# A change to a kernel

A Trainium2 kernel in raw Bass. Each change is traced through the code before it is run; then its result is given, and at the end why.

## The inputs

From the reference program:

~~~python
D_MODEL = 1024
BATCH = 1
SEQ = 256
DEPTH = 1
D_MIX = D_MODEL
RWKV_WIDTH = D_MIX // 2
RWKV_HEAD_DIM = 64
RWKV_HEADS = RWKV_WIDTH // RWKV_HEAD_DIM
DECAY_LORA = 64
ICLR_LORA = 64
GATE_LORA = 128
GLA_V_WIDTH = D_MIX - RWKV_WIDTH
GLA_HEADS = 4
GLA_DV = GLA_V_WIDTH // GLA_HEADS
GLA_DK = GLA_DV // 2
GLA_K_WIDTH = GLA_HEADS * GLA_DK
GLA_GATE_LORA = 16
GLA_TAU = 16.0
GLA_CHUNK = 16
N_GROUPS = 4
EXPERTS_PER_GROUP = 8
N_EXPERTS = N_GROUPS * EXPERTS_PER_GROUP
TOP_K = 2
D_EXPERT = 512
MOE_BLOCK = 128
RMS_EPS = 1e-6
RWKV_GN_EPS = 64e-5
RWKV_SPLITS = (RWKV_WIDTH, RWKV_WIDTH, RWKV_WIDTH, DECAY_LORA, DECAY_LORA, ICLR_LORA, ICLR_LORA, GATE_LORA)
GLA_SPLITS = (GLA_K_WIDTH, GLA_K_WIDTH, GLA_V_WIDTH, GLA_GATE_LORA, GLA_GATE_LORA, GLA_V_WIDTH)
RWKV_COLS = sum(RWKV_SPLITS)
D_IN_PROJ = RWKV_COLS + sum(GLA_SPLITS)
DEPTH_2 = 2
GRID_W = 64
CTX_LEN = 256
HEAD_DIM = 64
A_HEADS = 8
A_KV_HEADS = 2
A_GROUP = A_HEADS // A_KV_HEADS
B_HEADS = 4
C_GROUPS = 4
def setup_inputs(seed=0):
    out = dict(first_inputs(seed))
    for name, value in second_inputs(seed + 1).items():
        if name != "x":
            out[name + "_2"] = value
    return out
def setup_inputs(seed=0):
    import zlib
    import numpy as np
    out = dict(_drawn_inputs(seed))
    spreads = {}
    factors = {'rw_w2_f': 2.878,
     'rw_w2_b': 5.372,
     'rw_a0_b': 3.223,
     'rw_k_k': 2.775,
     'rw_ln_b': 8.0,
     'moe_b_coarse': 5.755,
     'moe_b_fine': 4.007,
     'norm_g_2': 2.901,
     'qk_g_2': 8.0,
     'diff_lam_2': 5.869,
     'diff_subln_g_2': 6.459}
    for name, (base, spread) in spreads.items():
        noise = np.random.default_rng([zlib.crc32(name.encode()), seed]).standard_normal(out[name].shape)
        drawn = base * np.exp(spread * noise) if base else spread * noise
        out[name] = jnp.asarray(drawn.astype(out[name].dtype))
    for name, factor in factors.items():
        out[name] = (out[name] * factor).astype(out[name].dtype)
    return out
~~~

## The kernel

This version passes the check below. Parts that the changes do not touch are left out, as marked.

~~~python
from contextlib import ExitStack
import math
import numpy as np
import concourse.bass as bass
from concourse import mybir
F32 = mybir.dt.float32
F32R = mybir.dt.float32r
BF16 = mybir.dt.bfloat16
U16 = mybir.dt.uint16
I32 = mybir.dt.int32
ACT = mybir.ActivationFunctionType
ALU = mybir.AluOpType
AX_X = mybir.AxisListType.X
P = 128
D = 1024
KT = D // P
# ... lines 17 to 20 left out
HD = 64
# ... lines 22 to 33 left out
RCOL = 64
# ... lines 35 to 41 left out
N_ADA = 2 * NMOD * D // FB
S_WOUT = S_ADA + N_ADA
S_MOE = S_WOUT + 4
CAP = 32
# ... lines 46 to 79 left out
D_WOUT = D_MERGE + 18
D_FFN1 = D_WOUT + 4
D_LAYER = D_FFN1 + 3 * B_FFN
N_DRAM = DRAM_LAYER + 2 * D_LAYER
N_ATT = 33
# ... lines 85 to 91 stand in the diff
MASKC = [("mask4", 1024), ("level", 1792), ("reset", 1024)]
ADA_G = 16
N_ADG = -(-N_ADA // ADA_G)
ADA_TURN = 3
ADA_PREP, ADA_MAT, ADA_GLA, ADA_GMAT = 12, 1, 16, 8
# ... lines 97 to 102 left out
def build(nc, slabs, xT, ctxT, small, mixp, attc, keepc, maskc, out):
# ... lines 104 to 106 left out
    CK, NCK = places(KEEPC)
    CM, NCM = places(MASKC)
    ctx = ExitStack()
    with ctx:
# ... lines 111 to 118 left out
        mods = sb("mods", 288)
        xt_ = sb("xt", KT * T2)
        ht_at = -(-nc.sbuf_base // 32) * 32
        ht_ = sb("ht", KT * T2)
        ac_at = -(-nc.sbuf_base // 32) * 32
# ... lines 124 to 129 stand in the diff
        def over(name, base, first, n):
            return nc.alloc_sbuf_tensor_at(name, [P, n], F32R, offset=base + 4 * first)
        def v3_(t, a):
            return t[:, :].rearrange("p (a b) -> p a b", a=a)
# ... lines 134 to 150 left out
        AMODC = wk[:, 18048:18056]
# ... lines 152 to 155 left out
        bank = [ctx.enter_context(nc.psum_tensor(f"bank{i}", [P, 512], F32)) for i in range(8)]
# ... lines 157 to 163 left out
        HT = v3(ht_, 0, KT, T2)
        H1 = XT[:, :, TX:T2]
        AC = v3(ac_, 0, KT, T2)
        MOD = v4(mods, 0, 2, 72, 2)
        IDENT = keep[:, CK["ident"][0]:CK["ident"][0] + P]
        O1024 = keep[:, CK["o1024"][0]:CK["o1024"][0] + P]
        O128 = keep[:, CK["o128"][0]:CK["o128"][0] + P]
        BO64 = keep[:, CK["bo64"][0]:CK["bo64"][0] + P]
        ROT = keep[:, CK["rot"][0]:CK["rot"][0] + P]
        def pc(name, i=0, n=1):
            o = SM[name][0] + i
            return par[:, o:o + n]
        def b3(b, a=None):
            return bank[b][:, :].rearrange("p (a b) -> p a b", a=a)
# ... lines 178 to 189 left out
        W_VT = W_KH + 1024
# ... lines 191 to 207 left out
        EYE = ht_[:, 2560:2560 + HD]
        HALF = [slice(HD * r, HD * (r + 1)) for r in range(2)]
# ... lines 210 to 226 left out
        OT = v3(wk, W_VT, 4, TX)
# ... lines 228 to 231 left out
        CEN, SQM, RSM, TB = (v3(ac_, 1024 * i, 4, TX) for i in range(4))
        MIX = v3(ht_, 0, 8, TX)
        SIL = v3(ht_, 2048, 4, TX)
        RSG = v3(ht_, 3072, 4, TX)
# ... lines 236 to 240 left out
        COMB = v3(rs, 0, 2, NE)
        XG = [v4(wk, 2048 * i, KT, GB, CAP) for i in range(2)]
        NST = P // CAP
        DS = D // NST
        htk = over("htk", ht_at, 0, 4096)
        HTK = [v3(htk, 2048 * i, 2, D) for i in range(2)]
# ... lines 247 to 256 left out
        PB = v3(rs, 64, 2, GB * NGR)
        RH = v4(rs, 160, 2, GB * NGR, 2)
        OVE = rs[:, 352:352 + NOVF].bitcast(I32)
        OVN = rs[:, 368:369].bitcast(I32)
# ... lines 261 to 307 left out
        AMOD = v3(tiny, 16, 8, 2)
        GMOD = v3(tiny, 32, 8, 2)
        NM = tiny[:, 48:52]
        RSUM = tiny[:, 52:56]
# ... lines 312 to 323 left out
        def sem(name):
            return sems[name]
        for name in (
            "consts xin ctxin attin sq ss sd hs hn xr slab_used proj projc shifted lin lora sig vtr vtrc cpre exps "
            "prep kk kks kk2 kkq kkd ktr ktrc mat matc w1 w1c sa sac yb ybc stp stc "
            "gu_ gu2 gln gpre gexp gprep gtr gtrc gmat gmatc gst gstc go goc ym ymc ysq yv yvd ybon ybc2 yg gsq gss "
            "gssd gsil mixr wo silc adm adr adt modc lam lamd lame lg rout2 gg uu sl fm fh av dd ad whi wlo hh hl "
# ... lines 331 to 335 left out
                sems[f"{name}{g}"] = ctx.enter_context(nc.semaphore(f"s_{name}{g}"))
        reused = {"csq": ("w1", 4), "css": ("ktr", 2), "csd": ("ktrc", 2), "chs": ("w1c", 4), "chn": ("sa", 4),
                  "chh": ("sac", 4), "chl": ("yb", 4), "cgg": ("ybc", 4), "cuu": ("lora", 4), "csl": ("sig", 2),
                  "cfm": ("cpre", 2), "cfh": ("exps", 2), "cav": ("prep", 2), "cdd": ("stp", 2), "cad": ("stc", 2), "rx": ("kk", 1), "rxe": ("kks", 1), "posd": ("kkq", 1),
                  "s4": ("ao0", 24), "st": ("ao1", 24), "gi": ("x10", 28), "xe": ("x11", 28), "tki": ("tb0", 24),
# ... lines 341 to 347 stand in the diff
            return reused[name][1] + n
        ld = [ctx.enter_context(nc.semaphore(f"s_slab{i}")) for i in range(NSLOT + NXTRA)]
        cld = [ctx.enter_context(nc.semaphore(f"s_unit{i}")) for i in range(2)]
        def slot(n):
            if n < S_MOE:
# ... lines 353 to 383 left out
        for which in range(1, 5):
# ... lines 385 to 403 left out
        PARTS = [(slice(0, GB), slice(0, GB)), (slice(NLEAD + PERIOD, NB, PERIOD), slice(GB, NLEAD + NPER))]
        PARTS += [(slice(NLEAD + i, NB, PERIOD), slice(NLEAD + NPER * k, NLEAD + NPER * (k + 1)))
# ... lines 406 to 453 left out
        def att_slab(l, i):
# ... lines 455 to 459 left out
            h, part = divmod(i - 11, 3)
            return s + merge_half(h) + (0, 2, 1)[part]
        def att_whi(l, i):
# ... lines 463 to 468 left out
            h, part = divmod(i - 11, 3)
# ... lines 470 to 540 left out
        def _(pool):
# ... lines 542 to 552 left out
            for u in range(4):
                d = u // 2
                for lv in range(6):
                    for g in range(2):
# ... lines 557 to 562 left out
                        for r in HALF:
                            ins = pool.tensor_tensor(AO[g][r], MT[r, 4 * g:4 * g + 4, r],
                                                     LEVEL[r, d, lv:lv + 1, r].to_broadcast([HD, 4, HD]), ALU.mult)
# ... lines 566 to 591 left out
            def add_squares(n, T):
                for j in range(1, 3 if n == 4 else 6):
                    pool.wait_ge(sem("sq"), KT * n + j + 1)
                    if j > 1:
                        pool.wait_ge(sem("sacc"), count("sacc", added(n - 1) + j - 1))
                    pool.tensor_tensor(HT[:, 0, 0:T], HT[:, 0, 0:T], HT[:, j, 0:T], ALU.add).then_inc(sem("sacc"), 1)
# ... lines 598 to 613 left out
        def _(pe):
# ... lines 615 to 635 left out
            def root_rows(n, T):
                rows = T // RCOL
                tiles = (3, 4, 0, 5, 6, 7) if n == 4 else (0, 6, 7)
                for j in tiles:
                    if j:
                        pe.wait_ge(sem("sq"), KT * n + j + 1)
# ... lines 642 to 648 stand in the diff
                            owed[0] = 0
                mm.then_inc(sem("ss"), 1)
                pe.wait_ge(sem("rrow"), count("rrow", n - 3))
                for c in range(rows):
                    mm = pe.matmul(bank[4][:, c * RCOL:(c + 1) * RCOL], IDENT[0:rows, c:c + 1].to_broadcast([rows, P]),
                                   RSR[0:rows, :], start=c == 0, stop=c == rows - 1)
                mm.then_inc(sem("rsb"), 1)
# ... lines 656 to 665 left out
            def ada(k):
                for _ in range(k):
# ... lines 668 to 677 left out
                    for k in range(KT):
                        strip = slice(32 * (k % 4), 32 * (k % 4) + 32)
# ... lines 680 to 694 left out
            def lora(d, b0):
                lo = 64 * d
                for kind, (wname, tile) in enumerate((("w2", 12), ("a2", 13))):
                    for j in range(4):
                        mm = pe.matmul(b3(b0 + 2 * kind + j // 2, 2)[:, j % 2, :],
# ... lines 700 to 702 left out
            for n in range(N_WIN):
# ... lines 704 to 710 left out
                for half in range(2):
                    o, c = b3(n % 4, 2)[:, half, :], slice(half * P, (half + 1) * P)
                    if n >= N_SPL:
                        group(o, [(w, HT[:, k, 0:TX]) for k, w in enumerate(w8(S_WIN + n, half))],
# ... lines 715 to 731 left out
                if n == 6:
                    pe.wait_ge(sem("kk"), 1)
                    for j in range(4):
                        mm = pe.matmul(b3(4 + j // 2, 2)[:, j % 2, :], BO64, SQM[:, j, :], start=True, stop=True)
# ... lines 736 to 741 left out
            for tt in range(2):
                for j in range(4):
                    mm = pe.transpose(bank[2 + tt][:, j * P:(j + 1) * P], p_tile(8 + j)[:, tt * P:(tt + 1) * P], IDENT)
            mm.then_inc(sem("vtr"), 1)
            for d in range(2):
# ... lines 747 to 752 left out
                for k, src in enumerate((BT, KH)):
                    for j in range(4):
                        mm = pe.transpose(bank[k][:, j * P:(j + 1) * P], src[:, j, ts * P:(ts + 1) * P], IDENT)
# ... lines 756 to 758 left out
                for step in range(2):
# ... lines 760 to 776 left out
                    for lv in range(7):
# ... lines 778 to 792 left out
                        if lv:
                            for g in range(2):
                                pe.wait_ge(sem(f"x1c{g}"), 6 * u + lv)
                                for h in range(4):
                                    c = slice(h * HD, (h + 1) * HD)
# ... lines 798 to 822 left out
                    for h in range(8):
                        c = slice(h * HD, (h + 1) * HD)
                        pe.matmul(bank[1][HALF[d], c], TTI[h // 4][HALF[d], h % 4, :], W1[HALF[d], c],
                                  start=h == 0, stop=h == 7)
                    for h in range(8):
                        c = slice(h * HD, (h + 1) * HD)
# ... lines 829 to 832 left out
                    if step == 0:
                        for term in range(2):
                            for h in range(8):
                                j, lo = h // 2, 64 * (h % 2)
                                hs = slice(h * HD, (h + 1) * HD)
# ... lines 838 to 841 left out
                    for term in range(2 + step):
                        for h in range(8):
                            j, lo = h // 2, 64 * (h % 2)
                            hs = slice(h * HD, (h + 1) * HD)
# ... lines 846 to 852 left out
            for d in range(2):
                for j in range(2):
                    mm = pe.matmul(b3(d, 2)[:, j, :], mp("gw2")[32 * d:32 * d + 16, j * P:(j + 1) * P],
                                   p_tile(19)[32 * d:32 * d + 16, :], start=True, stop=True)
            mm.then_inc(sem("gu_"), 1)
            pe.wait_ge(sem("ybc"), 4)
            for tt in range(2):
                for h in range(4):
                    mm = pe.transpose(bank[2 + tt][:, h * P:(h + 1) * P], GV[:, h, tt * P:(tt + 1) * P], IDENT)
            mm.then_inc(sem("gtr"), 1)
            ada(ADA_GLA)
            pe.wait_ge(sem("gprep"), 1)
            for d in range(2):
                for j in range(2):
                    mm = pe.transpose(b3(4, 4)[:, 2 * d + j, :], KG[:, 2 * d + j, d * P:(d + 1) * P], IDENT)
            mm.then_inc(sem("gtr"), 1)
            pe.wait_ge(sem("gtrc"), 1)
            for d in range(2):
                for tt in range(2):
                    for j in range(2):
                        for par in range(2):
                            lo = 64 * par
                            tok = slice(tt * P, (tt + 1) * P)
                            mm = pe.matmul(b3(2 * d + par, 4)[:, 2 * tt + j, :], KG[lo:lo + 64, 2 * d + j, tok],
# ... lines 877 to 880 left out
            for d in range(2):
                for h in range(4):
                    lo = 64 * (h % 2)
                    mm = pe.matmul(b3(5, 4)[lo:lo + 64, 2 * d + h // 2, :], KGT[:, d, h // 2, lo:lo + 64],
# ... lines 885 to 889 left out
            for term in range(3):
                for tt in range(2):
                    d = 1 - tt
                    for j in range(2):
                        for par in range(2):
                            lo, h = 64 * par, 2 * j + par
                            tok = slice(tt * P, (tt + 1) * P)
# ... lines 897 to 899 left out
                            mm = pe.matmul(b3(par, 4)[:, 2 * tt + j, :], a, v, start=term == tt == j == 0,
                                           stop=term == 2 and tt == j == 1)
                            if term == 2 and tt == j == 1:
                                mm.then_inc(sem("go"), 1)
            pe.wait_ge(sem("goc"), 2)
            for j in range(4):
# ... lines 906 to 913 stand in the diff
                mm = pe.matmul(b3(j // 2, 2)[:, j % 2, :], BO64, TB[:, j, :], start=True, stop=True)
            mm.then_inc(sem("ybc2"), 1)
            for j in range(4):
# ... lines 917 to 926 stand in the diff
                slab_wait(pe, S_WOUT + n)
                for half in range(2):
                    group(b3(n, 2)[:, half, :], [(w, MIX[:, k, :]) for k, w in enumerate(w8(S_WOUT + n, half))],
                          "wo" if half else None)
# ... lines 931 to 937 left out
            for half in range(2):
                for tt in range(2):
                    for k in range(4):
                        mm = pe.transpose(bank[4 + 2 * tt + half][:, k * P:(k + 1) * P],
                                          H1[:, 4 * half + k, tt * P:(tt + 1) * P], IDENT)
# ... lines 943 to 951 left out
            def put(o, a, b, start, stop, signal=None):
                mm = pe.matmul(o, a, b, start=start, stop=stop)
                if signal is not None:
                    mm.then_inc(sem(signal), 1)
                elif owed[0]:
                    mm.then_inc(sem("slab_used"), owed[0])
                    owed[0] = 0
            def gather(g, q):
# ... lines 960 to 964 left out
                o = b3(3 if g else 3 + q, 2)
                for i in range(2):
                    k = 2 * q + i
                    for tt in range(2):
                        for hl in range(2):
                            put(o[:, i, :], HTK[hl][:, tt, k * P:(k + 1) * P], S4[g % 2][:, tt, :, :].rearrange("p b s -> p (b s)"),
                                tt == hl == 0, tt == hl == 1, "gi" if i == tt == hl == 1 else None)
            def owner(g, b):
                pe.wait_ge(sem("s4"), count("s4", g + 1))
                for i in range(GB):
                    for f in range(NST):
                        for tt in range(2):
                            put(bank[b][CAP * f:CAP * f + CAP, 2 * i:2 * i + 2], S4[g % 2][:, tt, i, :].bitcast(F32),
# ... lines 978 to 988 left out
            def ctx_sums():
                for j in range(KT):
                    pe.wait_ge(sem("csq"), count("csq", j + 1))
                    put(bank[1][:, 0:TX], O1024, CHT[:, j, :], j == 0, j == KT - 1, "css" if j == KT - 1 else None)
            def ctx_unit(u):
# ... lines 994 to 998 left out
                if kind == "down":
                    pe.wait_ge(sem("cav"), count("cav", 2 * k + 2))
                    for j in range(KT):
                        c = slice(j * P, (j + 1) * P)
# ... lines 1003 to 1007 left out
                        group(b3(UNIT_BANK[j // 2 % 2], 2)[:, j % 2, :], pairs3, "cdd")
                else:
                    for ft in range(FT):
                        c = slice(ft * P, (ft + 1) * P)
# ... lines 1012 to 1016 left out
            def gate_up(b):
                for j in range(4):
# ... lines 1019 to 1023 left out
                    for i in range(2):
                        k = 2 * j + i
                        x = XG[b // GB % 2][:, k, b % GB, :]
                        for f in range(NST):
                            put(bank[0][CAP * f:CAP * f + CAP, 0:DS], x, w[:, i, f, :], k == 0, k == KT - 1,
# ... lines 1029 to 1046 left out
            def combine(b):
                pe.wait_ge(sem("ylo"), count("ylo", b + 1))
                pe.wait_ge(sem("st"), count("st", b + 1))
                for d in range(2):
                    for hl in range(2):
                        for f in range(NST):
                            rows = slice(CAP * f, CAP * f + CAP)
# ... lines 1054 to 1171 left out
            for l in range(2):
# ... lines 1173 to 1189 left out
                def project_first():
# ... lines 1191 to 1206 left out
                    pe.matmul(bank[6][:, 0:2], BO64, LAMV[:, 0:2], start=True, stop=True).then_inc(sem("lamd"), 1)
# ... lines 1208 to 1250 left out
                def rows(i, ss, b, tt):
# ... lines 1252 to 1297 left out
                for n in range(nu):
                    g, part = n % 4, n // 4
# ... lines 1300 to 1394 left out
                for j in range(8):
# ... lines 1396 to 1412 left out
                    for k in range(KT):
                        if j == 0:
                            pe.wait_ge(sem("ol"), count("ol", 8 * l + k + 1))
# ... lines 1416 to 1421 left out
        def _(act):
            steps = [0]
            def then(ins):
                steps[0] += 1
                ins.then_inc(sem("act_step"), 1)
                act.wait_ge(sem("act_step"), steps[0])
# ... lines 1428 to 1445 left out
            def norm(n, T, ph=None, high=None):
# ... lines 1447 to 1459 left out
                if n <= 3:
                    act.activation(rs[:, 0:T], bank[7][:, 0:T], ACT.Sqrt, bias=pc("eps", 0)).then_inc(sem("sd"), 1)
# ... lines 1462 to 1464 left out
                if n >= 3:
                    l, k = (n - 3) // 3, (n - 3) % 3
                    if ph is not None:
                        for j in range(KT):
                            act.wait_ge(sem("hs"), 8 * (n - 3) + j + 1)
                            for half in range(T // TX):
                                c = slice(half * TX, (half + 1) * TX)
                                ins = act.activation(high[j][:, c], HT[:, j, c], ACT.Identity,
                                                     bias=MOD[:, l, 24 * k + j, half:half + 1])
                            ins.then_inc(sem("hh"), 1)
                        return
                    for j in range(KT + 1):
                        if j < KT:
                            act.wait_ge(sem("hs"), 8 * (n - 3) + j + 1)
                            for half in range(T // TX):
                                o = HT[:, j, half * TX:(half + 1) * TX]
                                ins = act.activation(o, o, ACT.Identity, bias=MOD[:, l, 24 * k + j, half:half + 1],
                                                     scale=AMOD[:, j, half:half + 1])
                            ins.then_inc(sem("hn"), 1)
                        if high is not None and j:
                            act.wait_ge(sem("hn"), 16 + 8 * ((n - 3) // 3) + j)
                            act.activation(high[j - 1][:, 0:T], HT[:, j - 1, 0:T], ACT.Copy).then_inc(sem("hh"), 1)
# ... lines 1487 to 1504 left out
            for j in range(KT):
                act.wait_ge(sem("hn"), j + 1)
                act.activation(WHX[:, j, :], HT[:, j, 0:TX], ACT.Copy).then_inc(sem("hh"), 1)
# ... lines 1508 to 1510 left out
            act.activation(CSIL[:, :, 30:32], pc("c", 0, 16).rearrange("p (a b) -> p a b", b=2), ACT.Silu
                           ).then_inc(sem("silc"), 1)
            def decays(d, b0):
                for kind, (dst, bias) in enumerate(((SG_, "w0"), (BT, "a0"))):
                    act.wait_ge(sem("lora"), 2 * d + kind + 1)
                    for j in range(4):
                        ins = act.activation(dst[:, j, :], b3(b0 + 2 * kind + j // 2, 2)[:, j % 2, :], ACT.Sigmoid,
                                             bias=pc(bias, 4 * d + j))
                ins.then_inc(sem("sig"), 1)
            def powers(d):
                act.wait_ge(sem("cpre"), d + 1)
                inc, exc, s = (CI_, CX_, -KAPPA) if d == 0 else (CX_, CI_, KAPPA)
                act.activation(C_, inc, ACT.Exp, scale=s)
                act.activation(KR[:, :, :, 0, :], exc.rearrange("p a (t n) -> p a t n", t=2), ACT.Exp, scale=s)
                act.activation(SG_, inc, ACT.Exp, scale=-s)
                act.activation(CR, CR, ACT.Exp, scale=-KAPPA).then_inc(sem("exps"), 1)
            for n in range(N_WIN):
                if n == 8:
# ... lines 1529 to 1532 left out
                    act.activation(SQM, SQM, ACT.Sqrt).then_inc(sem("kkq"), 1)
# ... lines 1534 to 1539 left out
                act.activation(o, b3(n % 4, 2), ACT.Copy).then_inc(sem("projc"), 1)
# ... lines 1541 to 1546 left out
            for d in range(2):
# ... lines 1548 to 1555 left out
                for step in range(2):
                    u = 2 * d + step
                    ada(ADA_MAT)
                    for lv in range(1, 7):
                        for g in range(2):
                            act.wait_ge(sem(f"x1{g}"), 7 * u + lv + 1)
                            r = slice(0, P) if lv < 6 else HALF[1 - d]
# ... lines 1563 to 1571 left out
                    act.activation(SA, bank[1][:, :], ACT.Copy, scale=-1.0).then_inc(sem("sac"), 1)
            act.wait_ge(sem("gu2"), 1)
            then(act.activation(AB_, U_, ACT.Abs))
            then(act.activation(AB_, AB_, ACT.Exp, scale=-1.0))
            act.activation(AB_, AB_, ACT.Ln, bias=pc("eps", 2)).then_inc(sem("gln"), 1)
# ... lines 1577 to 1582 left out
            act.activation(GE1[:, 0:2, :], GCI_[:, 0:2, :], ACT.Exp, scale=1 / TAU)
            act.activation(GE1[:, 2:4, :], AB_[:, 2:4, :], ACT.Exp, scale=-1 / TAU)
            act.activation(GE3[:, 0:2, :], GCI_[:, 0:2, :], ACT.Exp, scale=-1 / TAU)
            act.activation(GE3[:, 2:4, :], AB_[:, 2:4, :], ACT.Exp, scale=1 / TAU)
            act.activation(CRG, CRG, ACT.Exp, scale=1 / TAU).then_inc(sem("gexp"), 1)
# ... lines 1588 to 1591 left out
            for par in range(2):
                act.wait_ge(sem("go"), par + 1)
                for tt in range(2):
                    ins = act.activation(OT[:, par:4:2, tt * P:(tt + 1) * P], b3(par, 4)[:, 2 * tt:2 * tt + 2, :],
                                         ACT.Copy)
                ins.then_inc(sem("goc"), 1)
            act.activation(SIL, GOG, ACT.Silu).then_inc(sem("gsil"), 1)
# ... lines 1599 to 1612 stand in the diff
            act.activation(RC[0], RC[0], ACT.Exp)
            act.activation(RT[1], RT[1], ACT.Exp).then_inc(sem("rxe"), 1)
            def gathered(g, q):
                act.wait_ge(sem("gi"), count("gi", 4 * g + q + 1))
                if g >= 2:
# ... lines 1618 to 1635 left out
            def ctx_root():
                act.wait_ge(sem("css"), count("css", 1))
                act.activation(RSC, bank[1][:, 0:TX], ACT.Sqrt, bias=pc("eps", 0)).then_inc(sem("csd"), 1)
            def ctx_shift():
                for j in range(KT + 1):
                    if j < KT:
                        act.wait_ge(sem("chs"), count("chs", j + 1))
                        act.activation(CHT[:, j, :], CHT[:, j, :], ACT.Identity, bias=MOD[:, 0, j, 1:2],
                                       scale=AMODC[:, j:j + 1]).then_inc(sem("chn"), 1)
# ... lines 1645 to 1665 left out
            for b in range(NB + 1):
# ... lines 1667 to 1669 left out
                if b >= 2:
                    act.wait_ge(sem("yd"), count("yd", b - 1))
                    act.activation(YHL[:, 0, :], bank[2][:, 0:DS], ACT.Copy, scale=TW[:, b - 2, 1:2]).then_inc(sem("yhi"), 1)
# ... lines 1673 to 1698 left out
            act.activation(YHL[:, 0, :], bank[2][:, 0:DS], ACT.Copy, scale=TW[:, NB - 1, 1:2]).then_inc(sem("yhi"), 1)
# ... lines 1700 to 1730 left out
            for l in range(2):
# ... lines 1732 to 1740 left out
                act.activation(LAME, bank[6][:, 0:2], ACT.Exp, scale=64.0).then_inc(sem("lame"), 1)
# ... lines 1742 to 1744 left out
                for i in range(14):
# ... lines 1746 to 1756 left out
                    if i == 6:
                        act.wait_ge(sem("vt"), v0 + 2)
                        act.activation(VA, b3(6, 4), ACT.Copy).then_inc(sem("vtc"), 1)
                    if i >= 1:
# ... lines 1761 to 1763 left out
                        act.activation(RQ[(i - 1) % 2][:, 0:T], bank[2 + (i - 1) % 2][:, 0:T], ACT.Sqrt,
                                       bias=pc("eps", 0)).then_inc(sem("qsd"), 1)
# ... lines 1766 to 1788 left out
                def exps(n):
# ... lines 1790 to 1793 left out
                    for m in range(2):
                        c = 2 * (n % 2) + m
                        act.activation(PR[n % 2][m][:, k0:T2], bank[c][:, k0:T2], ACT.Exp, bias=NM[:, c:c + 1],
                                       scale=HD ** -0.5, accum_out=RSUM[:, c:c + 1]).then_inc(sem("ex"), 1)
# ... lines 1798 to 1823 left out
                for h in range(4):
                    act.wait_ge(sem("yss"), 4 * l + h + 1)
                    act.activation(YS[h][:, 0:tq], bank[4 + h][:, 0:tq], ACT.Sqrt, bias=pc("eps", 0)).then_inc(sem("ysd"), 1)
# ... lines 1827 to 1858 left out
        def _(dve):
            steps = [0]
            def then(ins):
                steps[0] += 1
                ins.then_inc(sem("dve_step"), 1)
                dve.wait_ge(sem("dve_step"), steps[0])
# ... lines 1865 to 1875 left out
            def norm(n, T, ph=None, h0=None, high=None):
# ... lines 1877 to 1885 left out
                else:
                    root = bank[4][:, 0:T]
                    dve.reciprocal(RSR[0:T // RCOL, :], RSR[0:T // RCOL, :]).then_inc(sem("rrow"), 1)
                    dve.wait_ge(sem("rsb"), count("rsb", n - 3))
                if n >= 3:
                    for j in range(KT + 2):
                        if j < KT and ph is None:
                            tt_(HT[:, j, 0:T], XT[:, j, 0:T], root, ALU.mult).then_inc(sem("hs"), 1)
# ... lines 1894 to 1925 left out
            def ada(k):
                ada_due[0] += k
                while ada_n[0] < N_ADG and (ada_due[0] == N_ADA or ada_due[0] >= ADA_G * (ada_n[0] + 1) + ADA_TURN):
# ... lines 1929 to 1931 left out
                    bias = pc("bada", 2 * ADA_G * g, 2 * m).rearrange("p (s a b) -> p s a b", a=2, b=1)
                    tt_(mods[:, 4 * ADA_G * g:4 * ADA_G * g + 4 * m].rearrange("p (s a b) -> p s a b", a=2, b=2),
                        bank[6 + g % 2][:, 256:320].rearrange("p (a s b) -> p s a b", a=2, b=2)[:, 0:m],
                        bias.to_broadcast([P, m, 2, 2]), ALU.add).then_inc(sem("modc"), 1)
# ... lines 1936 to 1940 left out
            for j in range(KT):
                dve.wait_ge(sem("hh"), j + 1)
                tt_(WHL[:, j, :], HT[:, j, 0:TX], WHX[:, j, :].bitcast(F32), ALU.subtract).then_inc(sem("hl"), 1)
            SH = [v3(ac_, 3072 + 512 * i, 2, TX) for i in range(2)]
            for n in range(8):
# ... lines 1946 to 1955 left out
                if n == 3:
# ... lines 1957 to 1961 left out
                    tt_(SQM, KK, KK, ALU.mult).then_inc(sem("kk"), 1)
# ... lines 1963 to 1968 left out
            tt_(KK, KK, SQM, ALU.mult).then_inc(sem("kkd"), 1)
# ... lines 1970 to 1976 left out
            for d in range(2):
# ... lines 1978 to 1981 left out
                then(tt_(CI_.rearrange("p a (t n) -> p (a t) n", t=2), c8, c8[:, :, 63:64].to_broadcast([P, 8, P]),
# ... lines 1983 to 1987 left out
                for j in range(4):
                    ins = ts_(KH[:, j, :], BT[:, j, :], pc("ka", j), OMKA[:, j:j + 1], ALU.mult, ALU.add)
# ... lines 1990 to 2001 left out
                for step in range(2):
# ... lines 2003 to 2008 left out
                    if u == 0:
                        then(tt_(EYE, IDENT[:, 0:HD], IDENT[:, HD:P], ALU.add))
                    eye = EYE.rearrange("p (a b) -> p a b", a=1).to_broadcast([P, 4, HD])
                    def blocks(b):
                        return bank[b][:, 0:256].rearrange("p (a b) -> p a b", a=4)
                    for lv in range(7):
                        for g in range(2):
                            if lv == 0:
                                dve.wait_ge(sem(f"x1{g}"), 7 * u + 1)
                                tt_(TI[g], eye, blocks(3 * g), ALU.subtract)
                                tt_(TTI[g], eye, AO[g], ALU.subtract).then_inc(sem(f"tu{g}"), 1)
# ... lines 2020 to 2032 left out
                    if step == 0:
                        dve.wait_ge(sem("stp"), d + 1)
                        tt_(ST, bank[4][:, 0:256].rearrange("p (a b) -> p a b", a=4),
                            CR.rearrange("p (a b) -> p a b", b=1).to_broadcast([P, 4, HD]), ALU.mult
# ... lines 2037 to 2039 left out
                    (tt_(y, y, b3(5, 4), ALU.add) if d else dve.tensor_copy(y, b3(5, 4))).then_inc(sem("ybc"), 1)
            dve.wait_ge(sem("gu_"), 1)
            for d in range(2):
                for j in range(2):
                    ins = ts_(U_[:, 2 * d + j, :], b3(d, 2)[:, j, :], pc("gb", 2 * d + j), None, ALU.add)
            ins.then_inc(sem("gu2"), 1)
            dve.wait_ge(sem("gln"), 1)
# ... lines 2047 to 2050 left out
            then(tt_(GCI_.rearrange("p a (t n) -> p (a t) n", t=2), c8, c8[:, :, 63:64].to_broadcast([P, 8, P]),
# ... lines 2052 to 2055 left out
            dve.wait_ge(sem("gexp"), 1)
            for d in range(2):
                o = slice(2 * d, 2 * d + 2)
                stt(QH[:, o, :], PT_[:, 15:17, :], HD ** -0.5, GE1[:, o, :], ALU.mult, ALU.mult)
                ins = tt_(KG[:, o, :], PT_[:, 17:19, :], GE3[:, o, :], ALU.mult)
            ins.then_inc(sem("gprep"), 1)
            ada(ADA_GLA - 2)
            for n in range(4):
                d, par = n // 2, n % 2
                dve.wait_ge(sem("gmat"), n + 1)
                m = MASK4[:, d, P:2 * P].rearrange("p (a b) -> p a b", a=1).to_broadcast([P, 2, P])
                for tt in range(2):
                    ins = tt_(DT[:, d, tt, par:4:2, :], b3(n, 4)[:, 2 * tt:2 * tt + 2, :], m, ALU.mult)
                ins.then_inc(sem("gmatc"), 1)
            dve.wait_ge(sem("gst"), 1)
            tt_(STG.rearrange("p a b c -> p (a b) c"), b3(5, 4),
                CRG.rearrange("p (a b) -> p a b", b=1).to_broadcast([P, 4, P]), ALU.mult).then_inc(sem("gstc"), 1)
            ada(ADA_GMAT)
            dve.wait_ge(sem("ym"), 1)
            for h in range(2):
                ins = tt_(CEN[:, 2 * h:2 * h + 2, :], YT[:, 2 * h:2 * h + 2, :], b3(h, 2), ALU.subtract)
            ins.then_inc(sem("ymc"), 1)
            then(tt_(TB, PT_[:, 0:4, :], KDS, ALU.mult))
            for j in range(4):
# ... lines 2080 to 2087 stand in the diff
            dve.wait_ge(sem("ybc2"), 1)
            for h in range(2):
# ... lines 2090 to 2102 stand in the diff
            ada(N_ADA - ada_due[0])
            for n in range(4):
                dve.wait_ge(sem("wo"), n + 1)
                x = XT[:, 2 * n:2 * n + 2, 0:TX]
                ins = tt_(x, x, b3(n, 2), ALU.add)
# ... lines 2108 to 2110 left out
            for tt in range(2):
                ins = tt_(LG[:, tt, :], bank[tt][:, 0:36], pc("rb", 0, 36), ALU.add)
            then(ins)
            def b1(r, n):
                return r.rearrange("p (a b) -> p a b", b=1).to_broadcast([P, 2, n])
# ... lines 2116 to 2127 left out
            then(tt_(RT[0].rearrange("p t (g e) -> p t g e", g=NG), fine.rearrange("p t (g e) -> p t g e", g=NG),
                     RC[3].rearrange("p t (g e) -> p t g e", e=1).to_broadcast([P, 2, NG, EPG]), ALU.add))
# ... lines 2130 to 2137 left out
            def low_turned(i):
                c = slice((i % 2) * 512, (i % 2) * 512 + 512)
                tt_(HTK[1][:, i // 2, c], bank[4 + i][:, :], HTK[0][:, i // 2, c].bitcast(F32), ALU.subtract
                    ).then_inc(sem("tkl"), 1)
            def ranks(part):
                at, e = PARTS[part]
                return tt_(PB[:, :, at], bank[2][:, 0:2 * NE].rearrange("p (a b) -> p a b", a=2)[:, :, e], RT[5][:, :, e], ALU.mult)
            def choose(g):
# ... lines 2146 to 2150 left out
                slot = IO[:, 0:CAP].rearrange("p (a b s) -> p a b s", a=1, b=1).to_broadcast([P, 2, GB, CAP])
                rank = PB[:, :, GB * g:GB * g + GB].rearrange("p t (b s) -> p t b s", s=1).to_broadcast([P, 2, GB, CAP])
# ... lines 2153 to 2166 left out
            then(dve.reciprocal(R1[3], R1[3]))
            tt_(COMB, RT[1], b1(R1[3], NE), ALU.mult)
            for tt in range(2):
                ins = dve.tensor_copy(RH[:, tt, 0:NB, 0:1], TID[:, tt:tt + 1].rearrange("p (a b) -> p a b", a=1).to_broadcast([P, NB, 1]))
# ... lines 2171 to 2177 left out
            for part in range(1, len(PARTS)):
                at, e = PARTS[part]
                dve.tensor_copy(RH[:, :, at, 1], COMB[:, :, e])
                ranks(part)
            tt_(PBE, bank[2][:, 0:2 * NE].rearrange("p (a b) -> p a b", a=2), RT[5], ALU.mult)
            then(dve.tensor_copy(CNT, bank[2][:, 2 * NE:3 * NE]))
            then(tt_(IND, CNT.rearrange("p (e k) -> p e k", k=1).to_broadcast([P, NE, NCAP]),
                     THR.rearrange("p (e k) -> p e k", e=1).to_broadcast([P, NE, NCAP]), ALU.is_gt))
# ... lines 2186 to 2189 left out
            def row(r, n):
                return r.rearrange("p (a b) -> p a b", a=1).to_broadcast([P, n, r.shape[1]])
            turn_ = JS.rearrange("p (a b) -> p a b", b=1).to_broadcast([P, NOVF, NE])
# ... lines 2193 to 2338 left out
            for l in range(2):
# ... lines 2340 to 2385 left out
                def scale(n):
# ... lines 2387 to 2409 left out
                def merged_low(j):
                    dve.wait_ge(sem("oh"), count("oh", 8 * l + j + 1))
                    tt_(ACR[:, j, 0:tq], AC[:, j, 0:tq], merged_high(l, j)[:, 0:tq].bitcast(F32), ALU.subtract
                        ).then_inc(sem("ol"), 1)
# ... lines 2414 to 2496 left out
def _kept():
    eye = np.eye(P)
    block = np.kron(np.eye(2), np.ones((HD, HD))) / HD
# ... lines 2500 to 2505 left out
    return np.concatenate([eye, np.full((P, P), 1 / D), np.full((P, P), 1 / P), block, rot], 1).astype(np.float32)
def _attention_consts():
# ... lines 2508 to 2514 left out
    rows = TX // grid_w
    nf = HD // 4
    inv = np.power(np.float32(10000.0), -np.arange(nf, dtype=np.float32) / np.float32(nf)).astype(np.float32)
    row = np.repeat(np.arange(rows, dtype=np.float32), grid_w)
    col = np.tile(np.arange(grid_w, dtype=np.float32), rows)
# ... lines 2520 to 2522 left out
def _slabs(g):
# ... lines 2524 to 2528 left out
    gates = np.zeros((D, P), np.float32)
# ... lines 2530 to 2550 left out
    for l in range(2):
# ... lines 2552 to 2569 left out
        for at, br in enumerate((0, 2, 1)):
            b = wb[br][heads] if br == 0 else wb[br]
            for h in range(2):
                m = s + D_MERGE + 6 * at + 3 * h
                for c in range(2):
                    out[m + c] = _cols(w, 2816 + D * br + (2 * h + c) * FB, FB)
# ... lines 2576 to 2579 left out
def _small(g):
    SM, n = places(SMALL)
    out = np.zeros((P, n), np.float32)
    def put(name, v):
        o, k = SM[name]
        out[:, o:o + k] = v
    put("ln1", _chan(g["ln1_w"][0]))
    put("mu", _chan(g["rw_mu"][0]))
    put("w0", np.concatenate([_chan(g["rw_w0_f"][0]), _chan(g["rw_w0_b"][0])], 1))
    put("a0", np.concatenate([_chan(g["rw_a0_f"][0]), _chan(g["rw_a0_b"][0])], 1))
    for name, src in (("kk", "rw_k_k"), ("ka", "rw_k_a"), ("lnw", "rw_ln_w"), ("lnb", "rw_ln_b"),
                      ("gn", "gla_norm_w"), ("ln2", "ln2_w")):
        put(name, _chan(g[src][0]))
    put("rk", _chan(g["rw_r_k"][0].reshape(-1)))
    put("gb", np.concatenate([_chan(g["gla_gb_f"][0]), _chan(g["gla_gb_b"][0])], 1))
    put("lnf", _chan(g["ln_f_w"]))
    put("rb", np.tile(np.concatenate([g["moe_b_coarse"][0], g["moe_b_fine"][0]])[None], (P, 1)))
    put("ng", _chan(g["norm_g_2"]))
    put("qkg", np.tile(g["qk_g_2"].reshape(8, HD).T, (2, 1)))
    put("sub", g["diff_subln_g_2"].T)
    put("lam", np.tile(g["diff_lam_2"].reshape(8, HD).T, (2, 1)))
# ... lines 2601 to 2607 stand in the diff
    out = np.zeros((P, n), np.float32)
    r = np.concatenate([g["moe_w_coarse"][0], g["moe_w_fine"][0]], 1)
    parts = {
        "router": r.reshape(KT, P, 36).transpose(1, 0, 2).reshape(P, -1),
        "w2": np.concatenate([g["rw_w2_f"][0], g["rw_w2_b"][0]], 0),
# ... lines 2613 to 2624 left out
def kernel(**inputs):
# ... lines 2626 to 2638 left out
    return np.ascontiguousarray(o.transpose(2, 1, 0).reshape(1, TX, D))
~~~

## The check

Each version is built for the chip and then run in the instruction-level simulator with its race detector on. The run must end, and the outputs must be finite and agree with the reference within bounds. A version can fail by a data race, a semaphore race, a deadlock, NaN or inf, wrong values, a read of memory that it has not written, or a refusal by the build. The simulator fills memory that was never written with NaN and refuses most reads of bytes that still belong to an earlier tile. The race detector takes semaphore waits and drains, with what follows from them, as order. Queue order serves between TensorE's matmuls and transposes, except in the row-tile case below; on another engine it does not order a compute instruction's write after an earlier compute instruction's read, whatever the distance. It also counts as data races, when nothing orders them, two engines on one PSUM bank and 32-partition quadrant, reads included; two matmuls from different row tiles of one tiling mode into one bank and quadrant; and two Pool instructions in which different Q7 cores both read or both write the same 16 partitions, the cores being counted from each operand's start partition. A wait on an engine's compute instruction covers its earlier compute instructions. Most reads of SBUF or PSUM bytes last written under another tensor's name are refused, padding included.

## Change 1, to the kernel above

~~~diff
--- before.py
+++ after.py
@@ -85,7 +85,7 @@
 SMALL = [("ln1", 8), ("mu", 15), ("w0", 8), ("a0", 8), ("kk", 4), ("ka", 4), ("rk", 4), ("lnw", 4),
          ("lnb", 4), ("gb", 4), ("gn", 4), ("ln2", 8), ("lnf", 8), ("rb", 36), ("ng", 48), ("qkg", 8),
          ("sub", 2), ("lam", 8), ("bada", 144), ("c", 16), ("eps", 3),
-         ("erow", 15)]
+         ("erow", 31), ("eblk", 62)]
 MIXP = [("router", 288), ("w2", 512), ("a2", 512), ("g2", 512), ("gw2", 256)]
 ATTC = [("cs", 1024), ("c128", 128), ("s128", 128), ("cos", 256), ("sin", 256)]
 KEEPC = [("ident", 128), ("o1024", 128), ("o128", 128), ("bo64", 128), ("rot", 128)]
@@ -124,6 +124,7 @@
         ac_ = sb("ac", KT * T2)
         rs = sb("rs", T2)
         RSR = rs[:, 0:RCOL]
+        YVR, GSR = rs[0:32, 0:RCOL], rs[0:16, RCOL:2 * RCOL]
         tiny = sb("tiny", 100)
         wk_at = -(-nc.sbuf_base // 32) * 32
         wk = sb("wk", 18464)
@@ -341,7 +342,8 @@
                   "tke": ("tb1", 24), "gd": ("tu0", 28), "ge": ("tu1", 28), "pr": ("x1c0", 24), "yd": ("x1c1", 24),
                   "td": ("mat", 32), "si": ("matc", 32), "yhi": ("proj", 14), "ylo": ("projc", 14), "cd": ("wo", 4),
                   "aw": ("gmat", 4), "al": ("gmatc", 4), "bh": ("shifted", 8), "bl": ("gtr", 2), "oh": ("gtrc", 2),
-                  "ol": ("goc", 2), "sacc": ("ym", 1), "rrow": ("ymc", 1), "rsb": ("ysq", 1)}
+                  "ol": ("goc", 2), "sacc": ("ym", 1), "rrow": ("ymc", 1), "rsb": ("ysq", 1),
+                  "yvr": ("gu_", 1), "yvb": ("gu2", 1), "yvc": ("gln", 1), "gsr": ("gexp", 1), "gsb": ("gprep", 1)}
         for name, (mixer, _) in reused.items():
             sems[name] = sems[mixer]
         def count(name, n):
@@ -642,7 +644,7 @@
                     else:
                         pe.wait_ge(sem("sacc"), count("sacc", added(n)))
                     for c in range(rows):
-                        mm = pe.matmul(bank[3][0:rows, 0:RCOL], pc("erow", 7 - c, rows), HT[:, j, c * RCOL:(c + 1) * RCOL],
+                        mm = pe.matmul(bank[3][0:rows, 0:RCOL], pc("erow", 15 - c, rows), HT[:, j, c * RCOL:(c + 1) * RCOL],
                                        start=j == tiles[0] and c == 0, stop=j == 7 and c == rows - 1)
                         if owed[0]:
                             mm.then_inc(sem("slab_used"), owed[0])
@@ -906,8 +908,9 @@
                 mm = pe.matmul(b3(j // 2, 2)[:, j % 2, :], BO64, YT[:, j, :], start=True, stop=True)
             mm.then_inc(sem("ym"), 1)
             pe.wait_ge(sem("ysq"), 1)
-            for j in range(4):
-                mm = pe.matmul(b3(2 + j // 2, 2)[:, j % 2, :], BO64, SQM[:, j, :], start=True, stop=True)
+            for r in range(16):
+                mm = pe.matmul(bank[2][0:32, 0:RCOL], pc("eblk", 30 - 2 * r, 32),
+                               SQM[:, r // 4, r % 4 * RCOL:(r % 4 + 1) * RCOL], start=r == 0, stop=r == 15)
             mm.then_inc(sem("yv"), 1)
             pe.wait_ge(sem("ybon"), 1)
             for j in range(4):
@@ -917,10 +920,23 @@
                 mm = pe.matmul(b3(4 + j // 2, 2)[:, j % 2, :], mp("g2")[:, j * P:(j + 1) * P], p_tile(14),
                                start=True, stop=True)
             mm.then_inc(sem("yg"), 1)
+            pe.wait_ge(sem("yvr"), count("yvr", 1))
+            for r in range(16):
+                mm = pe.matmul(bank[2 + r // 8][:, r % 8 * RCOL:(r % 8 + 1) * RCOL],
+                               IDENT[0:32, 2 * r:2 * r + 2].rearrange("p (a b) -> p a b", b=1).to_broadcast([32, 2, 64]),
+                               YVR, start=r % 8 == 0, stop=r % 8 == 7)
+            mm.then_inc(sem("yvb"), 1)
             pe.wait_ge(sem("gsq"), 1)
-            for j in range(4):
-                mm = pe.matmul(b3(2 + j // 2, 2)[:, j % 2, :], O128, SQM[:, j, :], start=True, stop=True)
+            for r in range(16):
+                mm = pe.matmul(bank[6][0:16, 384:384 + RCOL], pc("erow", 15 - r, 16),
+                               SQM[:, r // 4, r % 4 * RCOL:(r % 4 + 1) * RCOL], start=r == 0, stop=r == 15)
             mm.then_inc(sem("gss"), 1)
+            pe.wait_ge(sem("yvc"), count("yvc", 1))
+            pe.wait_ge(sem("gsr"), count("gsr", 1))
+            for r in range(16):
+                mm = pe.matmul(bank[2 + r // 8][:, r % 8 * RCOL:(r % 8 + 1) * RCOL],
+                               IDENT[0:16, r:r + 1].to_broadcast([16, P]), GSR, start=r % 8 == 0, stop=r % 8 == 7)
+            mm.then_inc(sem("gsb"), 1)
             ada(N_ADA - ada_n[0])
             pe.wait_ge(sem("mixr"), 1)
             for n in range(4):
@@ -1599,14 +1615,11 @@
             act.wait_ge(sem("ymc"), 1)
             act.activation(SQM, CEN, ACT.Square).then_inc(sem("ysq"), 1)
             act.wait_ge(sem("yv"), 1)
-            for h in range(2):
-                ins = act.activation(RSM[:, 2 * h:2 * h + 2, :], b3(2 + h, 2), ACT.Sqrt, bias=pc("eps", 1))
-            ins.then_inc(sem("yvd"), 1)
+            act.activation(YVR, bank[2][0:32, 0:RCOL], ACT.Sqrt, bias=pc("eps", 1)[0:32, :]).then_inc(sem("yvd"), 1)
             act.activation(SQM, OT, ACT.Square).then_inc(sem("gsq"), 1)
             act.wait_ge(sem("gss"), 1)
-            for h in range(2):
-                ins = act.activation(RSG[:, 2 * h:2 * h + 2, :], b3(2 + h, 2), ACT.Sqrt, bias=pc("eps", 0))
-            ins.then_inc(sem("gssd"), 1)
+            act.activation(GSR, bank[6][0:16, 384:384 + RCOL], ACT.Sqrt, bias=pc("eps", 0)[0:16, :], scale=D / P
+                           ).then_inc(sem("gssd"), 1)
             ada(N_ADA - ada_n[0])
             norm(1, TX)
             act.wait_ge(sem("rx"), count("rx", 1))
@@ -2080,8 +2093,12 @@
                 ins = ts_(TB[:, j, :], TB[:, j, :], pc("rk", j), None, ALU.mult)
             ins.then_inc(sem("ybon"), 1)
             dve.wait_ge(sem("yvd"), 1)
-            then(dve.reciprocal(RSM, RSM))
-            then(tt_(CEN, CEN, RSM, ALU.mult))
+            dve.reciprocal(YVR, YVR).then_inc(sem("yvr"), 1)
+            dve.wait_ge(sem("yvb"), count("yvb", 1))
+            for h in range(2):
+                ins = tt_(CEN[:, 2 * h:2 * h + 2, :], CEN[:, 2 * h:2 * h + 2, :], b3(2 + h, 2), ALU.mult)
+            ins.then_inc(sem("yvc"), 1)
+            dve.wait_ge(sem("yvc"), count("yvc", 1))
             for j in range(4):
                 ins = ts_(CEN[:, j, :], CEN[:, j, :], pc("lnw", j), pc("lnb", j), ALU.mult, ALU.add)
             then(ins)
@@ -2090,13 +2107,16 @@
                 ins = stt(TB[:, 2 * h:2 * h + 2, :], b3(h, 2), 64.0, PT_[:, 8 + 2 * h:10 + 2 * h, :], ALU.mult, ALU.mult)
             then(ins)
             then(tt_(CEN, CEN, TB, ALU.add))
+            dve.wait_ge(sem("gssd"), 1)
+            dve.reciprocal(GSR, GSR).then_inc(sem("gsr"), 1)
             dve.wait_ge(sem("yg"), 1)
             for h in range(2):
                 tt_(MIX[:, 2 * h:2 * h + 2, :], CEN[:, 2 * h:2 * h + 2, :], b3(4 + h, 2), ALU.mult)
-            dve.wait_ge(sem("gssd"), 1)
             dve.wait_ge(sem("gsil"), 1)
-            then(dve.reciprocal(RSG, RSG))
-            then(tt_(OT, OT, RSG, ALU.mult))
+            dve.wait_ge(sem("gsb"), count("gsb", 1))
+            for h in range(2):
+                ins = tt_(OT[:, 2 * h:2 * h + 2, :], OT[:, 2 * h:2 * h + 2, :], b3(2 + h, 2), ALU.mult)
+            then(ins)
             for h in range(4):
                 ins = stt(MIX[:, 4 + h, :], OT[:, h, :], pc("gn", h), SIL[:, h, :], ALU.mult, ALU.mult)
             ins.then_inc(sem("mixr"), 1)
@@ -2601,7 +2621,8 @@
     put("bada", _chan(g["b_ada_2"]))
     put("c", np.stack([_chan(g["c_2"][0]), _chan(g["c_ctx_2"])], 2).reshape(P, 16))
     put("eps", np.array([[RMS_EPS, GN_EPS, 1.0]]))
-    put("erow", np.eye(1, 15, 7) / D)
+    put("erow", np.eye(1, 31, 15) / D)
+    put("eblk", np.repeat(np.eye(2, 62, 30), 64, 0) / 64)
     return out
 def _mixp(g):
     MP, n = places(MIXP)
~~~

### Trace

**Step 1. The hunks, in order.**
- `SMALL`: `erow` goes from 15 to 31 columns and `eblk` with 62 columns is new, so `par` grows by 78 fp32 columns.
- `YVR = rs[0:32, 0:64]` and `GSR = rs[0:16, 64:128]` are new views of `rs`.
- `reused`: `yvr`, `yvb`, `yvc`, `gsr`, `gsb` take `gu_`, `gu2`, `gln`, `gexp`, `gprep`, each with base 1.
- `root_rows`: the selector offset goes from 7 - c to 15 - c.
- PE: the variance goes to bank 2 `[0:32, 0:64]`. Spread matmuls write banks 2 and 3. The GLA square sum goes to bank 6 `[0:16, 384:448]`, followed by a second spread into banks 2 and 3.
- ACT: two small square roots replace four large ones.
- DVE: small reciprocals, then multiplies by PSUM, with the `gssd` wait moved earlier.
- `_small`: new selector tables.

**Step 2. Do the selectors pick the right rows?** `np.eye(1, 31, 15)` has its one at index 15. Slice 15-c has it at local column c. In `root_rows`, rows is 4 or 8, so the last slice (c = 7) covers 8..15. With 16 columns, r = 0 covers 15..30 and r = 15 covers 0..15, both inside 31. `np.eye(2, 62, 30)` repeated 64 times puts lower partitions at column 30 and upper ones at 31. Slice 30-2r places them at 2r and 2r+1: r = 0 covers 30..61, r = 7 starts at 16, r = 15 covers 0..31. The scale 1/64 equals that in `_kept`'s `block`. Selection is exact.

**Step 3. Do the spreads return each value to its place?** For r = 9, the source is `SQM[:, 2, 64:128]` and the statistic sits in rows 18 and 19. The spread goes to bank 3, columns 64:128, which `b3(3, 2)` shows as its tile 0, i.e. j = 2, tokens 64:128. The stationary view `[32, 2, 64]` gives output partitions 0..63 row 18 and 64..127 row 19. For GLA, `IDENT[0:16, r:r+1]` spreads row r to all 128 partitions. At r = 15 this is bank 3, columns 448:512, j = 3. The layout agrees.

**Step 4. Is the GLA mean scaled correctly?** `erow` divides by 1024; `scale=D / P` is 8, giving sum/128, with eps added afterwards because ACT computes func(scale*in + bias). This equals the old O128 path. The GroupNorm path keeps `eps` index 1.

**Step 5. PSUM flags in banks 2 and 3.** The variance group starts at r = 0 and spans 16 matmuls in quadrant 0 of bank 2. The spreads start at r = 0 in bank 2 and r = 8 in bank 3; later column ranges find clear bits and overwrite. Only one group is open per bank. All spread matmuls contract from partition 0 (32 or 16 rows), so no two row tiles meet in a bank within a spread.

**Step 6. Are bank 2/3 accesses ordered across engines?** ACT reads bank 2, increments `yvd`; DVE waits on it, inverts `YVR`, increments `yvr`; PE waits and overwrites banks 2 and 3. DVE reads them after `yvb` and increments `yvc`. PE waits on `yvc` before the second spread. DVE reads that after `gsb`, and the output projection to those banks waits on `mixr`. Each handover has a wait.

**Step 7. Does bank 6 collide with the ada work?** DVE's ada reads `bank[6 + g % 2][:, 256:320]`. `CSIL[:, :, 30:32]`, `ADA_G = 16` and the 32-row strips suggest that a group accumulates over 16 units. A start flag in bank 6 clears bits in quadrant 0, so an open group there would be ruined. Which group is open? `MOD` has 72 = NMOD*8 entries and `bada` has 144, hence NMOD is 9; with FB = 256, N_ADA is 72. Units before this point are 12 + 4*(1 + 6) + 16 + 8 = 64, counting PE's calls; some of those lines are left out. The last of them, unit 63, lies in group 3 (48..63), which is in bank 7. Group 2 used bank 6, ended at 48 and is turned at 51. Group 4 (64..71) starts later. On this count bank 6 has no open group.

**Step 8. Simultaneous access to bank 6?** DVE's ada reads precede its `yvr` increment, and PE waits on `yvr` before `gss`. ACT's earlier ada work precedes `gsq`, which PE also awaits. After `gss`, ACT reads, `gssd` releases DVE, and PE waits on `gsr` before resuming `ada(N_ADA - ada_n[0])`. The `gsr` wait closes ACT's read against PE's ada writes. DVE's next ada comes after `gssd` as well.

**Step 9. Do the borrowed semaphores hold?** `count` gives 1 + 1 = 2 for each. `gu_` is incremented once by PE, then by DVE as `yvr`, after DVE's own wait on 1. `gu2` is DVE's; PE adds to it as `yvb` long after ACT went past its wait, through `gln` and what follows. `gln` and `gexp` come from ACT, are awaited by DVE, then raised by DVE. `gprep` is raised by DVE, awaited by PE, then raised by PE. None of the five mixer names appears elsewhere in the printed `reused` table. No earlier wait can be met by the later increment.

**Step 10. Can the new waits form a cycle?** PE: `ysq`, yv, `ybon`, ybc2, yg, `yvr`, yvb, `gsq`, gss, `yvc`, `gsr`, gsb. DVE: ybon, `yvd`, yvr, `yvb`, yvc, `ybc2`, `gssd`, gsr, `yg`, `gsil`, `gsb`, mixr. ACT: ysq, `yv`, yvd, gsq, `gss`, gssd. PE reaches gss needing only `ybon` and `yvr` from DVE, so `gssd` is reachable while DVE sits on it. `gsr` follows before DVE awaits `gsb`. No cycle.

**Step 11. Are the `rs` bytes free and written?** ACT writes all of `YVR` and `GSR` before DVE inverts them. `norm(1, TX)` overwrites `rs[:, 0:256]` only after the `ss` sum of the updated XT, behind `mixr` and thus behind `gsb`. `norm(0)`'s use is long past. Other mixer tenants of `rs` could only stand in omitted lines; none is printed in columns 0..127. The views belong to the same tensor, so the name is unchanged.

**Step 12. What waits went with the removed blocks?** `then(reciprocal)` and `then(tt_)` on CEN are replaced by `yvr`/`yvb` and by `dve.wait_ge(sem("yvc"), ...)` before the lnw step. For OT, `then(ins)` remains before the gn step. ACT's Square reads CEN before `yvd` and OT before `gsq`, and DVE writes each only after chains through those. ACT rewrites SQM only after `yv`.

**Step 13. Operand legality and space.** Each DVE multiply has one PSUM input. The ACT outputs and biases start at partition 0 with matching row counts. Matmul outputs stay within 512 columns of one bank. `par` grows by 312 bytes per partition; the full sum cannot be formed from printed lines. The statistic passes through a PE spread as `RSR` already does.

**Step 14. Weighing.** No printed line shows a fault. The riskiest access is the `gss` group in bank 6, closed by the unit count of 64 (group 3, in bank 7, is done and group 4 has not started) and by the waits on `yvr` and `gsr`. Remaining doubt lies in the hidden ada calls, hidden users of `rs`, and space. The forecast is a pass.

Verdict before the run: it passes the check (chance of passing: 84 in 100).

### Result

The version was refused by the build.

~~~text
AssertionError: matmul: the stationary operand (lhsT) lowers to [[640, 32], [1, 2], [0, 64]], which must be a [K, M] pattern with exactly one free dimension (got 3 dims including the partition dim); slice or rearrange lhsT so its free dims merge (the compiler back end: "RHS AP can only have one free dimension")
  line 2657, in kernel: build(nc, *args)
  line 615, in build: @block.tensor
  line 925, in _: mm = pe.matmul(bank[2 + r // 8][:, r % 8 * RCOL:(r % 8 + 1) * RCOL],
~~~

## Trying a fix

The build refuses the first spread matmul. Its stationary operand lowers to `[[640, 32], [1, 2], [0, 64]]`: 32 partitions stepping a 640-column row, then two columns one element apart, each repeated 64 times by step 0. A step of 1 over 2 followed by a step of 0 over 64 cannot merge, while `lhsT` may have only one free dimension. Step 3 checked which row each output partition receives, but not whether that view is a legal operand. The change's `[32, 2, 64]` broadcast set this off. A repair has to give partitions 0..63 row 2r and partitions 64..127 row 2r+1 through single-dimension operands. Two matmuls, each repeating one `IDENT` column 64 times into one `HALF`, do so without a new table. The second spread, `IDENT[0:16, r:r+1]`, already has one free dimension, as do the `erow` and `eblk` slices.

~~~diff
--- before.py
+++ after.py
@@ -923,7 +923,8 @@
             pe.wait_ge(sem("yvr"), count("yvr", 1))
             for r in range(16):
-                mm = pe.matmul(bank[2 + r // 8][:, r % 8 * RCOL:(r % 8 + 1) * RCOL],
-                               IDENT[0:32, 2 * r:2 * r + 2].rearrange("p (a b) -> p a b", b=1).to_broadcast([32, 2, 64]),
-                               YVR, start=r % 8 == 0, stop=r % 8 == 7)
+                for half in range(2):
+                    mm = pe.matmul(bank[2 + r // 8][HALF[half], r % 8 * RCOL:(r % 8 + 1) * RCOL],
+                                   IDENT[0:32, 2 * r + half:2 * r + half + 1].to_broadcast([32, HD]),
+                                   YVR, start=r % 8 == 0, stop=r % 8 == 7)
             mm.then_inc(sem("yvb"), 1)
             pe.wait_ge(sem("gsq"), 1)
~~~

Each stationary view now has one free dimension, 64 columns with step 0, like the broadcast in `root_rows`. The halves write different quadrants, so each half's start flag clears only its own bits, and both contract from partition 0, in one row tile. The last matmul still raises `yvb` for all 32. The remaining risk is a 32-row operand with 64 output columns at partition 64, and faults in the ACT and DVE hunks that the refusal hid; both look small. Chance of passing: 85 in 100.

The patched version passed the check.

The run confirms that the two one-column spreads build and that the whole change passes the check; the patched version was not run on a chip. The patch cures the fault and keeps the reduced statistics and small square roots. It gives up one thing: 32 matmuls in that spread where the change had 16. Bank 6, the borrowed semaphores and the moved `gssd` wait were never run apart from the rest. No other printed operand needs mending.

## Why change 1 failed

The deciding rule comes from the build's message: a matmul's stationary operand must be a `[K, M]` pattern with exactly one free dimension. Two free dims of more than one element each merge only where the outer step equals the inner step times the inner count, and here that product is 0.

Before the change these two statistics needed no separate spread. `BO64` and `O128`, plain slices of `keep` with one step-1 free dim, averaged the squares and put the result on every partition of the group, with one matmul for each `j`.

On a chip. The build refuses this version, so no program exists and nothing reaches a chip.

The trace in hindsight. Step 3 settled what the two-column view means without asking whether a stationary operand may take that form. Step 13, "Operand legality and space", then checked PSUM inputs, start partitions and the bank limit, and for the spread said only that the statistic passes "as `RSR` already does". That compares the moving operand; the stationary one was never lowered to steps and counts. Step 14's "No printed line shows a fault" is therefore false: the diff prints the refused view.

The printed code gave the contrast. The passing spread in `root_rows` uses `IDENT[0:rows, c:c + 1].to_broadcast([rows, P])`, one column and one step-0 dim, and the change's second spread has the same form. Only the two-column view puts a step-1 dim in front of a step-0 dim.

The selector indices of step 2 and the row placement of step 3 hold. The patched version keeps the semaphore bases, the bank 6 group and the wait chains, and passed; the count of 64 ada units still rests partly on left-out lines.

To carry over. When a change gives a matmul a rearranged or broadcast stationary operand, write its step and count pairs out: it needs exactly one free dim after merging, and a step-1 dim over a step-0 dim, each of more than one element, does not merge.
